# Gated trunk layer: gMLP branch, chunked HGRN2 branch, squared-ReLU feed-forward

A Trainium2 kernel in Tile, and a series of changes to it. Each change is traced through the code, then its result is given.

Weights arrive by DMA as 1024-column tiles in four `raw` buffers, and `split` turns each operand cut or summed from them into a high part `H` and a remainder `L`, so that `mm3` gets nearly full fp32 products from three matmuls per block; the gate and most `ff1` products run through `seven`, a seven-product block scheme. `norm_x` normalises the input into `hTH` and `hTL`, which feed the gMLP branch and, head by head, the HGRN2 recurrence, whose decays are built by radix-4 products in `hgrn_head`. Both branches are gated into `mixH` and `mixL`, projected, added to `x2`, normalised by `norm_to_T`, and sent through the feed-forward, whose last product accumulates in eight PSUM banks. The reciprocal root is formed on GpSimd by `rstd_of` with `ALU.pow`, from statistics that ScalarE sums through `accum_out` or VectorE forms with `bn_aggr`. Tile generates the waits for the tiles that instructions read and write, and a slot is reused once every accessor of its earlier tile has finished.

## The reference

~~~python
import jax, jax.numpy as jnp
from jax import lax
import numpy as np
D_MODEL = 1024
BATCH = 1
SEQ = 512
DEPTH = 1
CHUNK = 64
EPS = 1e-6
GMLP_BLOCK = 128
GMLP_GROUPS = 4
GMLP_GROUP_DIM = 128
GMLP_WIDTH = GMLP_GROUPS * GMLP_GROUP_DIM
HG_HEADS = 8
HG_DK = 128
HG_DV = D_MODEL // HG_HEADS
HG_WIDTH = HG_HEADS * HG_DK
HG_VWIDTH = HG_HEADS * HG_DV
N_BRANCH = 2
D_FF = 4 * D_MODEL
IN_SPLITS = (GMLP_WIDTH, GMLP_WIDTH, HG_WIDTH, HG_WIDTH, HG_VWIDTH, HG_VWIDTH, D_MODEL, D_MODEL)
IN_COLS = sum(IN_SPLITS)
kernel_name = "hybrid_gmlp_hgrn2_gated_trunk"
def rmsnorm(x, g):
    xf = x.astype(jnp.float32)
    y = xf * lax.rsqrt(jnp.mean(xf * xf, axis=-1, keepdims=True) + EPS)
    return (y * g.astype(jnp.float32)).astype(x.dtype)
def layernorm(x, g, b):
    xf = x.astype(jnp.float32)
    mu = jnp.mean(xf, axis=-1, keepdims=True)
    xc = xf - mu
    y = xc * lax.rsqrt(jnp.mean(xc * xc, axis=-1, keepdims=True) + EPS)
    return (y * g.astype(jnp.float32) + b.astype(jnp.float32)).astype(x.dtype)
def chunk_causal_mask(n):
    c = jnp.arange(n) // CHUNK
    return c[None, :] <= c[:, None]
def gmlp_branch(zu, zv, ln_g, ln_b, w_s, b_s):
    B, S, _ = zu.shape
    nb = S // GMLP_BLOCK
    u = jax.nn.gelu(zu, approximate=False)
    v = layernorm(jax.nn.gelu(zv, approximate=False), ln_g, ln_b)
    v = v.reshape(B, nb, GMLP_BLOCK, GMLP_GROUPS, GMLP_GROUP_DIM)
    w = jnp.where(chunk_causal_mask(GMLP_BLOCK)[None], w_s, 0).astype(v.dtype)
    mixed = jnp.einsum('gqp,bnpgc->bnqgc', w, v) + b_s.T.astype(v.dtype)[None, None, :, :, None]
    return u * mixed.reshape(B, S, GMLP_WIDTH)
def hgrn2_lower_bounds(lb_param):
    p = jax.nn.softmax(lb_param.astype(jnp.float32), axis=0)
    return jnp.cumsum(p, axis=0) - p[0]
def hgrn2_chunkwise(q, k, v, log_f):
    B, S, H, DK = q.shape
    DV = v.shape[-1]
    nc = S // CHUNK
    def to_chunks(t):
        return t.reshape(B, nc, CHUNK, H, t.shape[-1]).transpose(1, 0, 3, 2, 4)
    tri = jnp.tril(jnp.ones((CHUNK, CHUNK), dtype=bool))[:, :, None]
    def step(state, inp):
        qb, kb, vb, gb = inp
        cum = jnp.cumsum(gb, axis=2)
        o_inter = jnp.einsum('bhtk,bhkv->bhtv', qb * jnp.exp(cum), state)
        rel = cum[:, :, :, None, :] - cum[:, :, None, :, :]
        decay = jnp.exp(jnp.where(tri, rel, -jnp.inf))
        scores = jnp.einsum('bhtk,bhsk,bhtsk->bhts', qb, kb, decay)
        o_intra = jnp.einsum('bhts,bhsv->bhtv', scores, vb)
        last = cum[:, :, -1:, :]
        k_dec = kb * jnp.exp(last - cum)
        state = state * jnp.exp(last[:, :, 0, :])[..., None] + jnp.einsum('bhsk,bhsv->bhkv', k_dec, vb)
        return state, o_inter + o_intra
    state0 = jnp.zeros((B, H, DK, DV), jnp.float32)
    _, out = lax.scan(step, state0, (to_chunks(q), to_chunks(k), to_chunks(v), to_chunks(log_f)))
    return out.transpose(1, 0, 3, 2, 4).reshape(B, S, H, DV)
def hgrn2_branch(zq, zf, zi, zo, lb, layer_idx, norm_g):
    B, S, _ = zq.shape
    dt = zq.dtype
    zf32 = zf.astype(jnp.float32)
    if layer_idx == 0:
        log_f = jax.nn.log_sigmoid(zf32)
        k = jax.nn.sigmoid(-zf32)
    else:
        f = lb[None, None, :] + (1.0 - lb[None, None, :]) * jax.nn.sigmoid(zf32)
        log_f = jnp.log(f)
        k = 1.0 - f
    q = jax.nn.silu(zq.astype(jnp.float32))
    heads = lambda t, d: t.reshape(B, S, HG_HEADS, d)
    o = hgrn2_chunkwise(heads(q, HG_DK), heads(k, HG_DK),
                        heads(zi.astype(jnp.float32), HG_DV), heads(log_f, HG_DK))
    o = rmsnorm(o, norm_g) * jax.nn.silu(heads(zo.astype(jnp.float32), HG_DV))
    return o.reshape(B, S, HG_VWIDTH).astype(dt)
def setup_inputs(seed: int = 0) -> dict:
    key = jax.random.key(seed)
    ks = jax.random.split(key, 16)
    n = jax.random.normal
    f32 = jnp.float32
    return {
        "x": n(ks[0], (BATCH, SEQ, D_MODEL), f32),
        "w_in": n(ks[1], (DEPTH, D_MODEL, IN_COLS), f32) * D_MODEL ** -0.5,
        "gmlp_ln_g": 1.0 + 0.05 * n(ks[2], (DEPTH, GMLP_WIDTH), f32),
        "gmlp_ln_b": 0.02 * n(ks[3], (DEPTH, GMLP_WIDTH), f32),
        "gmlp_ws": n(ks[4], (DEPTH, GMLP_GROUPS, GMLP_BLOCK, GMLP_BLOCK), f32) * GMLP_BLOCK ** -0.5,
        "gmlp_bs": 1.0 + 0.05 * n(ks[5], (DEPTH, GMLP_GROUPS, GMLP_BLOCK), f32),
        "w_up_a": n(ks[6], (DEPTH, GMLP_WIDTH, D_MODEL), f32) * GMLP_WIDTH ** -0.5,
        "hg_lb": 0.5 * n(ks[7], (DEPTH, HG_WIDTH), f32),
        "hg_norm_g": 1.0 + 0.05 * n(ks[8], (DEPTH, HG_DV), f32),
        "w_up_b": n(ks[9], (DEPTH, HG_VWIDTH, D_MODEL), f32) * HG_VWIDTH ** -0.5,
        "w_out": n(ks[10], (DEPTH, D_MODEL, D_MODEL), f32) * D_MODEL ** -0.5,
        "norm_mix": 1.0 + 0.05 * n(ks[11], (DEPTH, D_MODEL), f32),
        "norm_ffn": 1.0 + 0.05 * n(ks[12], (DEPTH, D_MODEL), f32),
        "w_ff1": n(ks[13], (DEPTH, D_MODEL, D_FF), f32) * D_MODEL ** -0.5,
        "w_ff2": n(ks[14], (DEPTH, D_FF, D_MODEL), f32) * (0.5 * D_FF ** -0.5),
        "final_norm": 1.0 + 0.05 * n(ks[15], (D_MODEL,), f32),
    }
def reference(x, w_in, gmlp_ln_g, gmlp_ln_b, gmlp_ws, gmlp_bs, w_up_a, hg_lb, hg_norm_g,
              w_up_b, w_out, norm_mix, norm_ffn, w_ff1, w_ff2, final_norm):
    split_points = [int(s) for s in np.cumsum(IN_SPLITS)[:-1]]
    lower_bounds = hgrn2_lower_bounds(hg_lb)
    for l in range(DEPTH):
        h = rmsnorm(x, norm_mix[l])
        proj = h @ w_in[l]
        zu, zv, zq, zf, zi, zo, g_a, g_b = jnp.split(proj, split_points, axis=-1)
        y_a = gmlp_branch(zu, zv, gmlp_ln_g[l], gmlp_ln_b[l], gmlp_ws[l], gmlp_bs[l]) @ w_up_a[l]
        y_b = hgrn2_branch(zq, zf, zi, zo, lower_bounds[l], l, hg_norm_g[l]) @ w_up_b[l]
        mix = jax.nn.sigmoid(g_a) * y_a + jax.nn.sigmoid(g_b) * y_b
        x = x + mix @ w_out[l]
        h = rmsnorm(x, norm_ffn[l])
        x = x + jnp.square(jax.nn.relu(h @ w_ff1[l])) @ w_ff2[l]
    return rmsnorm(x, final_norm)
_drawn_inputs = setup_inputs
def setup_inputs(seed=0):
    import zlib
    import numpy as np
    out = dict(_drawn_inputs(seed))
    spreads = {}
    factors = {'gmlp_ln_g': 4.155,
     'gmlp_ln_b': 22.903,
     'gmlp_bs': 3.518,
     'hg_norm_g': 3.74,
     'norm_ffn': 3.98}
    for name, (base, spread) in spreads.items():
        noise = np.random.default_rng([zlib.crc32(name.encode()), seed]).standard_normal(out[name].shape)
        drawn = base * np.exp(spread * noise) if base else spread * noise
        out[name] = __import__('jax').numpy.asarray(drawn.astype(out[name].dtype))
    for name, factor in factors.items():
        out[name] = (out[name] * factor).astype(out[name].dtype)
    return out
~~~

## The kernel

This version passes the check below.

~~~python
from contextlib import ExitStack
import concourse.bass as bass
import concourse.tile as tile
from concourse import mybir
from concourse.masks import make_identity
from concourse._compat import with_exitstack
F32 = mybir.dt.float32
F32R = mybir.dt.float32r
I32 = mybir.dt.int32
AF = mybir.ActivationFunctionType
ALU = mybir.AluOpType
AX = mybir.AxisListType
P = 128
S = 512
D = 1024
NT = S // P
KD = D // P
EPS = 1e-6
NOPER = 9
NPLAIN = 4
NTAIL = 3
WARM = 4
GW = 512
NG = 4
NH = 8
DFF = 4096
NF = DFF // P
RADIX = [1, 4, 16]
PAIRS = [(1, 1), (2, 1), (3, 1), (2, 2), (3, 2), (3, 3)]
SELF = [(0, 0), (1, 0), (2, 0), (3, 0)]
ZU, ZV, ZQ, ZF, ZI, ZO, GA, GB = 0, 512, 1024, 2048, 3072, 4096, 5120, 6144
def _plan():
    names = []
    for g in range(2):
        names += [("tok", ZV + 256 * g, k) for k in (0, 1)]
    names += [("chan", ZU + 128 * g) for g in range(4)]
    for r in range(4):
        names += [("tok", ZI + 256 * r, k) for k in (0, 1)]
        for h in (2 * r, 2 * r + 1):
            names += [("chan", ZF + 128 * h), ("chan", ZQ + 128 * h)]
    for g in range(4):
        names += [("tok", ZO + 256 * g, k) for k in (0, 1)]
    names += [("upa", d) for d in range(4)]
    names += [("chan", GA + 128 * d) for d in range(8)]
    names += [("chan", GB + 128 * d) for d in range(8)]
    names += [("upb", d) for d in range(8)]
    for hf in range(2):
        names += [("out", hf, k) for k in range(4)]
    names += [("ff1", f) for f in range(NF)]
    names += [("ff2", f) for f in range(NF)]
    return names
@with_exitstack
def trunk_kernel(ctx: ExitStack, tc: tile.TileContext, A: dict, out: bass.AP):
    nc = tc.nc
    plan = _plan()
    index = {n: i for i, n in enumerate(plan)}
    cst = ctx.enter_context(tc.tile_pool(name="cst", bufs=1))
    wp = ctx.enter_context(tc.tile_pool(name="wp", bufs=1))
    ps = ctx.enter_context(tc.tile_pool(name="ps", bufs=1, space=bass.MemoryType.PSUM))
    def wraw(*name):
        i = index[name]
        raw = wp.tile([P, 1024], F32, tag="raw", bufs=4, name=f"raw{i}")
        nc.sync.dma_start(raw, A["w"][i])
        return raw
    def split(src, H, L):
        nc.scalar.activation(H, src, AF.Copy)
        nc.vector.tensor_tensor(L, src, H.bitcast(F32), ALU.subtract)
    def operand(src):
        H = wp.tile([P, S], F32R, tag="WH", bufs=NOPER, name="WH")
        L = wp.tile([P, S], F32R, tag="WL", bufs=NOPER, name="WL")
        split(src, H, L)
        return H, L
    def wload(*name):
        raw = wraw(*name)
        return operand(raw[:, :S]), operand(raw[:, S:])
    def blk(W, k, n=P):
        c, o = divmod(k * n, S)
        return W[c][0][:, o:o + n], W[c][1][:, o:o + n]
    def mm3(acc, pairs):
        n = len(pairs)
        for i, ((ah, al), (bh, bl)) in enumerate(pairs):
            nc.tensor.matmul(acc, ah, bh, start=i == 0, stop=False)
            nc.tensor.matmul(acc, ah, bl, start=False, stop=False)
            nc.tensor.matmul(acc, al, bh, start=False, stop=i == n - 1)
    def seven(nameA, nameB, rhs, pool, psum, dst):
        ra, rb = wraw(*nameA), wraw(*nameB)
        a11, a12, a21, a22 = ra[:, :S], ra[:, S:], rb[:, :S], rb[:, S:]
        s1, s2, s3, s4 = (wp.tile([P, S], F32, tag="S", bufs=4, name=f"s{i}") for i in range(4))
        def bank(tag, bufs, pool):
            t = pool.tile([P, S], F32, tag=tag, bufs=bufs, name="prod")
            return t[:, :256], t[:, 256:]
        p1, p6 = bank("ab", 4, psum)
        p5, p3 = bank("acc", 2, ps)
        p7, p4 = bank("ab", 4, psum)
        p2, _ = bank("hm", 2, ps)
        u2 = pool.tile([P, 256], F32, tag="u2", bufs=2, name="u2")
        u3 = pool.tile([P, 256], F32, tag="u3", bufs=2, name="u3")
        add = lambda o, x, y: nc.vector.tensor_tensor(o, x, y, ALU.add)
        def product(acc, src, i):
            W = operand(src)
            mm3(acc, [((W[0][:, k * P:(k + 1) * P], W[1][:, k * P:(k + 1) * P]),
                       (rhs[i][0][:, k, :], rhs[i][1][:, k, :])) for k in range(4)])
        nc.gpsimd.tensor_tensor(s1, a21, a22, ALU.add)
        nc.vector.tensor_tensor(s2, s1, a11, ALU.subtract)
        nc.gpsimd.tensor_tensor(s3, a11, a21, ALU.subtract)
        nc.vector.tensor_tensor(s4, a12, s2, ALU.subtract)
        (c11, c12), (c21, c22) = dst
        product(p1, a11, "11")
        u1 = pool.tile([P, 256], F32, tag="u1", bufs=2, name="u1")
        nc.scalar.copy(u1, p1)
        product(p6, s2, "t2")
        add(u2, u1, p6)
        product(p2, a12, "21")
        add(c11, u1, p2)
        product(p5, s1, "t1")
        product(p3, s4, "22")
        add(c12, u2, p5)
        add(c12, c12, p3)
        product(p7, s3, "t3")
        add(u3, u2, p7)
        add(c22, u3, p5)
        product(p4, a22, "t4")
        add(c21, u3, p4)
    def frames_operands(pool, H, L, tmp):
        q = {f"{j + 1}{l + 1}": (H[:, 4 * j:4 * j + 4, 256 * l:256 * l + 256],
                                 L[:, 4 * j:4 * j + 4, 256 * l:256 * l + 256])
             for j in range(2) for l in range(2)}
        x = dict(zip(q, tmp))
        for n in ("11", "21", "12", "22"):
            eng = nc.gpsimd if n[1] == "1" else nc.vector
            eng.tensor_tensor(x[n], q[n][0].bitcast(F32), q[n][1].bitcast(F32), ALU.add)
        out = {n: q[n] for n in ("11", "21", "22")}
        out["t3"] = q["12"]
        for n in ("t1", "t2", "t4"):
            out[n] = tuple(pool.tile([P, 4, 256], F32R, name=f"{n}{p}") for p in "HL")
        t1, t2, t3, t4 = x["11"], x["22"], x["12"], x["21"]
        nc.vector.tensor_tensor(t1, x["12"], x["11"], ALU.subtract)
        split(t1, *out["t1"])
        nc.vector.tensor_tensor(t3, x["22"], x["12"], ALU.subtract)
        nc.vector.tensor_tensor(t2, x["22"], t1, ALU.subtract)
        split(t2, *out["t2"])
        split(t3, *out["t3"])
        nc.vector.tensor_tensor(t4, x["21"], t2, ALU.subtract)
        split(t4, *out["t4"])
        return out
    ident = cst.tile([P, P], F32, name="ident")
    make_identity(nc, ident)
    neghalf = cst.tile([P, 8], F32, name="neghalf")
    nc.gpsimd.memset(neghalf, -0.5)
    ones = cst.tile([1, P], F32, name="ones")
    nc.gpsimd.memset(ones, 1.0)
    def gain(pool, psum, name):
        row = pool.tile([1, D], F32, tag="grow", bufs=1, name=f"row_{name}")
        nc.sync.dma_start(row, A[name].rearrange("(o n) -> o n", o=1))
        halves = []
        for i in range(2):
            pg = psum.tile([P, S], F32, tag="gain", bufs=2, name=f"g{i}_{name}")
            nc.tensor.matmul(pg, ones, row[:, i * S:(i + 1) * S], start=True, stop=True)
            halves.append(pg)
        return halves
    hng = cst.tile([P, 1], F32, name="hng")
    def rstd_of(pool, ms, n, eps, tag):
        r = pool.tile([P, n], F32, tag=f"rs_{tag}", bufs=2, name=f"rs_{tag}")
        nc.gpsimd.tensor_scalar(r, ms, eps, None, ALU.add)
        r2 = pool.tile([P, n], F32, tag=f"rr_{tag}", bufs=2, name=f"rr_{tag}")
        nc.gpsimd.tensor_tensor(r2, r, neghalf[:, :n], ALU.pow)
        return r2
    def rstd_of_halves(pool, ms, tag):
        e = pool.tile([P, 1], F32, tag=f"re_{tag}", bufs=2, name=f"re_{tag}")
        nc.gpsimd.tensor_scalar(e, ms[:, 0:1], EPS, None, ALU.add)
        return rstd_of(pool, ms[:, 1:2], 1, e, tag)
    def mean_square(junk, x, ms):
        nc.scalar.activation(junk, x, AF.Square, scale=D ** -0.5, accum_out=ms)
    def norm_to_T(pool, x_t, t, ssq, g, TH, TL):
        r = rstd_of_halves(pool, ssq, "n")
        xn = pool.tile([P, D], F32, tag="xn", bufs=2, name="xn")
        for half in range(2):
            hs = slice(half * S, (half + 1) * S)
            nc.vector.scalar_tensor_tensor(xn[:, hs], x_t[:, hs], r, g[half], ALU.mult, ALU.mult)
            pt = ps.tile([P, 4, P], F32, tag="hm", bufs=2, name="pt")
            for k in range(4):
                kk = 4 * half + k
                nc.tensor.transpose(pt[:, k, :], xn[:, kk * P:(kk + 1) * P], ident)
            dh = TH[:, 4 * half:4 * half + 4, t * P:(t + 1) * P]
            dl = TL[:, 4 * half:4 * half + 4, t * P:(t + 1) * P]
            split(pt, dh, dl)
    right = ExitStack()
    pr = right.enter_context(tc.tile_pool(name="pr", bufs=1, side="right"))
    o_n = pr.tile([P, NT, D], F32, name="o_n")
    right2 = ExitStack()
    ph = right2.enter_context(tc.tile_pool(name="ph", bufs=1, side="right"))
    hTH = ph.tile([P, KD, S], F32R, name="hTH")
    hTL = ph.tile([P, KD, S], F32R, name="hTL")
    right3 = ExitStack()
    pya = right3.enter_context(tc.tile_pool(name="pya", bufs=1, side="right"))
    yaH = pya.tile([P, NG, S], F32R, name="yaH")
    yaL = pya.tile([P, NG, S], F32R, name="yaL")
    left = ExitStack()
    gp = left.enter_context(tc.tile_pool(name="gp", bufs=1, side="left", reuse_waits="tile"))
    px_stack = ExitStack()
    px = px_stack.enter_context(tc.tile_pool(name="px", bufs=1, side="left", reuse_waits="tile"))
    ps_x = px_stack.enter_context(tc.tile_pool(name="ps_x", bufs=1, space=bass.MemoryType.PSUM))
    x_ts = []
    def load_x(t):
        x_t = px.tile([P, D], F32, tag="x_t", bufs=4, name=f"x_t{t}")
        nc.sync.dma_start(x_t, A["x"][t * P:(t + 1) * P, :])
        x_ts.append(x_t)
    def norm_x(t):
        junk = px.tile([P, D], F32, tag="junk", bufs=1, name="junk")
        ssq = px.tile([P, 1], F32, tag="ssq", bufs=2, name="ssq")
        mean_square(junk, x_ts[t], ssq)
        xg = px.tile([P, D], F32, tag="xg", bufs=2, name="xg")
        for half in range(2):
            hs = slice(half * S, (half + 1) * S)
            nc.vector.tensor_tensor(xg[:, hs], x_ts[t][:, hs], gbc[half], ALU.mult)
        r = rstd_of(px, ssq, 1, EPS, "n")
        dr = px.tile([P, P], F32, tag="dr", bufs=2, name="dr")
        nc.vector.tensor_scalar(dr, ident, r, None, ALU.mult)
        for half in range(2):
            pt = ps.tile([P, 4, P], F32, tag="hm", bufs=2, name="pt")
            for k in range(4):
                kk = 4 * half + k
                nc.tensor.matmul(pt[:, k, :], xg[:, kk * P:(kk + 1) * P], dr, start=True, stop=True)
            split(pt, hTH[:, 4 * half:4 * half + 4, t * P:(t + 1) * P],
                  hTL[:, 4 * half:4 * half + 4, t * P:(t + 1) * P])
    gbc = gain(px, ps_x, "norm_mix")
    load_x(0)
    load_x(1)
    warm = ps.tile([P, NT, P], F32, tag="hm", bufs=2, name="warm")
    for i in range(WARM):
        nc.tensor.matmul(warm[:, i % NT, :], ident, ident, start=True, stop=True)
    def chan_proj(name):
        W = wload("chan", name)
        acc = ps.tile([P, S], F32, tag="acc", bufs=2, name="acc")
        mm3(acc, [(blk(W, k), (hTH[:, k, :], hTL[:, k, :])) for k in range(KD)])
        return acc
    def tok_pair(W, tp):
        acc = ps.tile([P, 2, 256], F32, tag="acc", bufs=2, name="acc")
        for j in range(2):
            tt = slice((2 * tp + j) * P, (2 * tp + j + 1) * P)
            mm3(acc[:, j, :], [
                ((hTH[:, k, tt], hTL[:, k, tt]), blk(W[k // 4], k % 4, 256))
                for k in range(KD)
            ])
        return acc
    def tok_proj(c0, evac):
        W = [wload("tok", c0, k) for k in (0, 1)]
        for tp in range(2):
            evac(tp, tok_pair(W, tp))
    v = gp.tile([P, NT, GW], F32, name="v")
    norm_x(0)
    norm_x(1)
    WV = [[wload("tok", ZV, k) for k in (0, 1)]]
    load_x(2)
    load_x(3)
    WV.append([wload("tok", ZV + 256, k) for k in (0, 1)])
    wsT = gp.tile([P, NG, P], F32, name="wsT")
    nc.sync.dma_start(wsT[0:64, :, :], A["wsT"][0:64, :, :])
    nc.sync.dma_start(wsT[64:128, :, 64:128], A["wsT"][64:128, :, 64:128])
    nc.gpsimd.memset(wsT[64:128, :, 0:64], 0.0)
    lng = gp.tile([P, GW], F32, name="lng")
    nc.sync.dma_start(lng, A["gmlp_ln_g"].partition_broadcast(P))
    lnb = gp.tile([P, GW], F32, name="lnb")
    nc.sync.dma_start(lnb, A["gmlp_ln_b"].partition_broadcast(P))
    bs = gp.tile([P, NG * P], F32, name="bs")
    nc.sync.dma_start(bs, A["gmlp_bs"].partition_broadcast(P))
    for tp in range(2):
        if tp == 1:
            norm_x(2)
            norm_x(3)
        for g in range(2):
            nc.scalar.activation(v[:, 2 * tp:2 * tp + 2, g * 256:(g + 1) * 256],
                                 tok_pair(WV[g], tp), AF.Gelu)
    px_stack.close()
    for t in range(NT):
        stt6 = gp.tile([P, 6], F32, tag="bn6", bufs=2, name="bn6")
        nc.vector.bn_stats(stt6, v[:, t, :])
        mv = gp.tile([P, 2], F32, tag="mv", bufs=2, name="mv")
        nc.vector.bn_aggr(mv, stt6)
        r = rstd_of(gp, mv[:, 1:2], 1, EPS, "l")
        nc.vector.tensor_scalar(v[:, t, :], v[:, t, :], mv[:, 0:1], r, ALU.subtract, ALU.mult)
        nc.vector.tensor_tensor(v[:, t, :], v[:, t, :], lng, ALU.mult)
        nc.vector.tensor_tensor(v[:, t, :], v[:, t, :], lnb, ALU.add)
    for g in range(NG):
        zu = chan_proj(ZU + 128 * g)
        u = gp.tile([P, S], F32, tag="u", bufs=2, name="u")
        nc.scalar.activation(u, zu, AF.Gelu)
        pm = ps.tile([P, NT, P], F32, tag="hm", bufs=2, name="pm")
        for n in range(NT):
            nc.tensor.matmul(pm[:, n, :], v[:, n, g * P:(g + 1) * P], wsT[:, g, :], start=True, stop=True)
        m = gp.tile([P, NT, P], F32, tag="m", bufs=2, name="m")
        nc.vector.tensor_tensor(m, pm, bs[:, None, g * P:(g + 1) * P].broadcast_to([P, NT, P]), ALU.add)
        y = gp.tile([P, S], F32, tag="y", bufs=2, name="y")
        nc.vector.tensor_tensor(y, m.rearrange("p n q -> p (n q)"), u, ALU.mult)
        split(y, yaH[:, g, :], yaL[:, g, :])
    left.close()
    left = ExitStack()
    pz = left.enter_context(tc.tile_pool(name="pz", bufs=1, side="left", reuse_waits="tile"))
    left2 = ExitStack()
    hg = left2.enter_context(tc.tile_pool(name="hg", bufs=1, side="left", reuse_waits="tile"))
    ps_sc = left2.enter_context(tc.tile_pool(name="ps_sc", bufs=1, space=bass.MemoryType.PSUM))
    nc.sync.dma_start(hng, A["hg_norm_g"].rearrange("o v -> v o"))
    mask = []
    for lv, b in enumerate(RADIX):
        m = hg.tile([P, 320 if b == 1 else 384], I32, name=f"mask{b}")
        nc.sync.dma_start(m, A[f"mask{b}"])
        mask.append(m)
    scores = [hg.tile([P, NT, P], F32, name=f"scores{i}") for i in range(2)]
    for sc in scores:
        nc.gpsimd.memset(sc, 0.0)
    def proj_round(r):
        V = hg.tile([P, NT, 256], F32, tag="V", bufs=2, name=f"V{r}")
        def evac_v(tp, acc):
            nc.scalar.copy(V[:, 2 * tp:2 * tp + 2, :], acc)
        tok_proj(ZI + 256 * r, evac_v)
        heads = []
        for h in (2 * r, 2 * r + 1):
            zf = chan_proj(ZF + 128 * h)
            F = hg.tile([P, S], F32, tag="F", bufs=3, name=f"F{h}")
            K = hg.tile([P, S], F32, tag="K", bufs=3, name=f"K{h}")
            nc.scalar.activation(F, zf, AF.Sigmoid)
            nc.scalar.activation(K, zf, AF.Sigmoid, scale=-1.0)
            zq = chan_proj(ZQ + 128 * h)
            QX = hg.tile([P, S // 4, 11, 1], F32, tag="QX1", bufs=2, name=f"QX1_{h}")
            sq = hg.tile([P, S], F32, tag="sq", bufs=2, name=f"sq{h}")
            nc.scalar.activation(sq, zq, AF.Sigmoid)
            nc.vector.tensor_tensor(QX[:, :, 7:11, 0], zq.rearrange("p (g i) -> p g i", i=4),
                                    sq.rearrange("p (g i) -> p g i", i=4), ALU.mult)
            heads.append((h, F, K, QX))
        return V, heads
    def hgrn_head(V, h, F, K, QX):
        hc = slice((h % 2) * P, (h % 2 + 1) * P)
        sc = scores[h % 2]
        nc.vector.tensor_tensor(QX[:, :, 0:4, 0], QX[:, :, 7:11, 0],
                                F.rearrange("p (g i) -> p g i", i=4), ALU.mult)
        T = F
        for lv, b in enumerate(RADIX):
            G, g = S // (4 * b), P // (4 * b)
            nx = 6 + 4 * (b == 1)
            T4 = T[:, :4 * G].rearrange("p (g i) -> p g i", i=4)
            def bc(t, n=G, b=b):
                return t[:, :, None].broadcast_to([P, n, b])
            nc.vector.tensor_tensor(QX[:, :, 4:6, :], QX[:, :, 2:4, :],
                                    T4[:, :, 1:3, None].broadcast_to([P, G, 2, b]), ALU.mult)
            nc.vector.tensor_tensor(QX[:, :, 6, :], QX[:, :, 5, :], bc(T4[:, :, 1]), ALU.mult)
            per = 1 if b == 1 else 2
            for t0 in range(0, NT, per):
                sp = ps_sc.tile([P, 512], F32, tag="sp", bufs=4, name=f"sp{h}_{b}_{t0}")
                w = nx * 32
                for j in range(per):
                    t = t0 + j
                    nc.tensor.matmul(
                        sp[:, j * w:(j + 1) * w].rearrange("p (g c) -> p g c", g=g),
                        K[:, t * P:(t + 1) * P],
                        QX[:, t * g:(t + 1) * g, 1:1 + nx, :].rearrange("p g x b -> p g (x b)"),
                        start=True, stop=True)
                spv = sp[:, :per * w].rearrange("p (g x b) -> p g x b", x=nx, b=b)
                mv = mask[lv].rearrange("p (g x b) -> p g x b", x=nx, b=b)
                scv = sc[:, t0:t0 + per, :].rearrange("p t (g i b) -> p (t g) i b", i=4, b=b)
                parts = [(0, 3, 1), (3, 2, 2), (5, 1, 3)] + ([(6, 4, 0)] if b == 1 else [])
                for x0, n, i0 in parts:
                    nc.vector.copy_predicated(scv[:, :, i0:i0 + n, :], mv[:, :, x0:x0 + n, :],
                                              spv[:, :, x0:x0 + n, :])
            b4 = 4 * b
            if b < 16:
                QN = hg.tile([P, S // (4 * b4), 7, b4], F32, tag=f"QX{b4}", bufs=2, name=f"QX{b4}_{h}")
                qn = QN[:, :, 0:4, :].rearrange("p g i (j b) -> p g i j b", b=b)
                n4 = 4
            else:
                QN = hg.tile([P, S], F32, tag="Q64", bufs=2, name=f"Q64_{h}")
                qn = QN.rearrange("p (g i j b) -> p g i j b", i=1, j=4, b=b)
                n4 = 1
            def grp(x, n4=n4):
                return x.rearrange("p (g i) b -> p g i b", i=n4)
            nc.gpsimd.tensor_copy(qn[:, :, :, 0, :], grp(QX[:, :, 0, :]))
            for j, x in ((1, 1), (2, 4), (3, 6)):
                nc.vector.tensor_tensor(qn[:, :, :, j, :], grp(QX[:, :, x, :]), grp(bc(T4[:, :, 0])), ALU.mult)
            U = hg.tile([P, G, 2], F32, tag=f"U{b}", bufs=2, name=f"U{b}_{h}")
            Tn = hg.tile([P, G], F32, tag=f"T{b}", bufs=2, name=f"T{b}_{h}")
            nc.vector.tensor_tensor(U[:, :, 1], T4[:, :, 2], T4[:, :, 3], ALU.mult)
            nc.vector.tensor_tensor(U[:, :, 0], T4[:, :, 1], U[:, :, 1], ALU.mult)
            nc.vector.tensor_tensor(Tn, T4[:, :, 0], U[:, :, 0], ALU.mult)
            kv = K.rearrange("p (g i b) -> p g i b", i=4, b=b)
            nc.vector.tensor_tensor(kv[:, :, 0:2, :], kv[:, :, 0:2, :],
                                    U[:, :, :, None].broadcast_to([P, G, 2, b]), ALU.mult)
            nc.vector.tensor_tensor(kv[:, :, 2, :], kv[:, :, 2, :], bc(T4[:, :, 3]), ALU.mult)
            QX, T = QN, Tn
        Q = QX
        sp = ps_sc.tile([P, 512], F32, tag="sp", bufs=4, name=f"sp{h}_64")
        for t in range(NT):
            nc.tensor.matmul(sp[0:64, t * 64:(t + 1) * 64], K[:, t * P:t * P + 64],
                             Q[:, t * P + 64:(t + 1) * P], start=True, stop=True)
        nc.scalar.copy(sc[0:64, :, 64:128], sp[0:64, 0:256].rearrange("p (t c) -> p t c", c=64))
        T2 = T.rearrange("p (t i) -> p t i", i=2)
        qv = Q.rearrange("p (t i b) -> p t i b", i=2, b=64)
        kv = K.rearrange("p (t i b) -> p t i b", i=2, b=64)
        Tt = hg.tile([P, NT], F32, tag="Tt", bufs=2, name=f"Tt_{h}")
        nc.vector.tensor_tensor(kv[:, :, 0, :], kv[:, :, 0, :],
                                T2[:, :, 1:2].broadcast_to([P, NT, 64]), ALU.mult)
        nc.vector.tensor_tensor(qv[:, :, 1, :], qv[:, :, 1, :],
                                T2[:, :, 0:1].broadcast_to([P, NT, 64]), ALU.mult)
        nc.vector.tensor_tensor(Tt, T2[:, :, 0], T2[:, :, 1], ALU.mult)
        pk = ps.tile([P, NT, P], F32, tag="hm", bufs=2, name=f"pk{h}")
        for t in range(NT - 1):
            nc.tensor.transpose(pk[:, t, :], K[:, t * P:(t + 1) * P], ident)
        kd = hg.tile([P, NT - 1, P], F32, tag="kd", bufs=1, name=f"kd{h}")
        nc.scalar.copy(kd, pk[:, :NT - 1, :])
        pst = ps.tile([P, NT, P], F32, tag="hm", bufs=2, name=f"pst{h}")
        for t in range(NT - 1):
            nc.tensor.matmul(pst[:, t, :], kd[:, t, :], V[:, t, hc], start=True, stop=True)
        st = hg.tile([P, NT - 1, P], F32, tag="st", bufs=1, name=f"st{h}")
        nc.vector.tensor_copy(st[:, 0, :], pst[:, 0, :])
        for t in range(1, NT - 1):
            nc.vector.scalar_tensor_tensor(st[:, t, :], st[:, t - 1, :], Tt[:, t:t + 1], pst[:, t, :],
                                           ALU.mult, ALU.add)
        po = ps.tile([P, NT, P], F32, tag="hm", bufs=2, name=f"po{h}")
        ssq = hg.tile([P, NT], F32, tag="hssq", bufs=2, name=f"hssq{h}")
        junk = hg.tile([P, P], F32, tag="hjunk", bufs=2, name="hjunk")
        for t in range(NT):
            nc.tensor.matmul(po[:, t, :], sc[:, t, :], V[:, t, hc], start=True, stop=t == 0)
            if t:
                nc.tensor.matmul(po[:, t, :], Q[:, t * P:(t + 1) * P], st[:, t - 1, :],
                                 start=False, stop=True)
            nc.scalar.activation(junk, po[:, t, :], AF.Square, accum_out=ssq[:, t:t + 1])
        r = rstd_of(hg, ssq, NT, P * EPS, "h")
        for t in range(NT):
            nc.vector.tensor_scalar(o_n[:, t, h * P:(h + 1) * P], po[:, t, :], r[:, t:t + 1], P ** 0.5,
                                    ALU.mult, ALU.mult)
    cur = proj_round(0)
    for r in range(4):
        V, heads = cur
        for hd in heads:
            hgrn_head(V, *hd)
        if r < 3:
            cur = proj_round(r + 1)
    for g in range(4):
        def evac_zo(tp, acc):
            sg = pz.tile([P, 2, 256], F32, tag="sg", bufs=2, name="sg")
            nc.scalar.activation(sg, acc, AF.Sigmoid)
            nc.vector.tensor_tensor(sg, acc, sg, ALU.mult)
            ov = o_n[:, 2 * tp:2 * tp + 2, g * 256:(g + 1) * 256]
            nc.vector.tensor_tensor(ov, ov, sg, ALU.mult)
        tok_proj(ZO + 256 * g, evac_zo)
    left2.close()
    pg = left.enter_context(tc.tile_pool(name="pg", bufs=1, side="left", reuse_waits="tile"))
    part = [pg.tile([P, KD, S], F32, name=f"part{i}") for i in range(2)]
    for d in range(KD):
        if d % 2 == 0:
            UA = wload("upa", d // 2)
        acc = ps.tile([P, S], F32, tag="acc", bufs=2, name="acc")
        mm3(acc, [(blk(UA, (d % 2) * NG + k), (yaH[:, k, :], yaL[:, k, :])) for k in range(NG)])
        nc.scalar.copy(part[0][:, d, :], acc)
    right3.close()
    def onto_channels(pool, h):
        H = pool.tile([P, S], F32R, name=f"ybH{h}")
        L = pool.tile([P, S], F32R, name=f"ybL{h}")
        py = ps.tile([P, NT, P], F32, tag="hm", bufs=2, name="py")
        for t in range(NT):
            nc.tensor.transpose(py[:, t, :], o_n[:, t, h * P:(h + 1) * P], ident)
        pyf = py.rearrange("p t v -> p (t v)")
        nc.scalar.activation(H, pyf, AF.Copy, scale=hng)
        nc.vector.scalar_tensor_tensor(L, pyf, hng, H.bitcast(F32), ALU.mult, ALU.subtract)
        return H, L
    left2 = ExitStack()
    pt = left2.enter_context(tc.tile_pool(name="pt", bufs=1, side="left", reuse_waits="tile"))
    ps_g = left2.enter_context(tc.tile_pool(name="ps_g", bufs=1, space=bass.MemoryType.PSUM))
    yb = [onto_channels(pg, h) for h in range(4)]
    rhs = frames_operands(pt, hTH, hTL, [part[1][:, 2 * i:2 * i + 2, :].rearrange("p d (l t) -> p (d l) t", l=2)
                                         for i in range(4)])
    for i, c0 in enumerate((GA, GB)):
        for d in range(0, KD, 2):
            g = part[1][:, d:d + 2, :] if i else pt.tile([P, 2, S], F32, tag="ga", bufs=2, name="ga")
            seven(("chan", c0 + 128 * d), ("chan", c0 + 128 * d + 128), rhs, pt, ps_g,
                  [[g[:, m, l * 256:(l + 1) * 256] for l in range(2)] for m in range(2)])
            nc.scalar.activation(g, g, AF.Sigmoid)
            if not i:
                ua = part[0][:, d:d + 2, :]
                nc.gpsimd.tensor_tensor(ua, ua, g, ALU.mult)
    left2.close()
    right2.close()
    pyb = left.enter_context(tc.tile_pool(name="pyb", bufs=1, side="left", reuse_waits="tile"))
    yb += [onto_channels(pyb, h) for h in range(4, NH)]
    pmix = right.enter_context(tc.tile_pool(name="pmix", bufs=1, side="right", reuse_waits="tile"))
    mixH = pmix.tile([P, KD, S], F32R, name="mixH")
    mixL = pmix.tile([P, KD, S], F32R, name="mixL")
    for d in range(KD):
        UB = wload("upb", d)
        acc = ps.tile([P, S], F32, tag="acc", bufs=2, name="acc")
        mm3(acc, [(blk(UB, k), yb[k]) for k in range(KD)])
        sb = part[1][:, d, :]
        nc.vector.tensor_tensor(sb, acc, sb, ALU.mult)
        nc.vector.tensor_tensor(sb, part[0][:, d, :], sb, ALU.add)
        split(sb, mixH[:, d, :], mixL[:, d, :])
    left.close()
    gbc2 = cst.tile([P, D], F32, tag="gbc", name="g_ffn")
    nc.sync.dma_start(gbc2, A["norm_ffn"].partition_broadcast(P))
    left = ExitStack()
    pr2 = left.enter_context(tc.tile_pool(name="pr2", bufs=1, side="left", reuse_waits="tile"))
    x2 = pr2.tile([P, NT, D], F32, name="x2")
    for t in range(NT):
        nc.sync.dma_start(x2[:, t, :], A["x"][t * P:(t + 1) * P, :])
    left2 = ExitStack()
    pr3 = left2.enter_context(tc.tile_pool(name="pr3", bufs=1, side="left", reuse_waits="tile"))
    h2H = pr3.tile([P, KD, S], F32R, name="h2H")
    h2L = pr3.tile([P, KD, S], F32R, name="h2L")
    pn_stack = ExitStack()
    pn = pn_stack.enter_context(tc.tile_pool(name="pn", bufs=1, side="left", reuse_waits="tile"))
    ps_stack = ExitStack()
    ps_f = ps_stack.enter_context(tc.tile_pool(name="ps_f", bufs=1, space=bass.MemoryType.PSUM))
    ssq2 = pn.tile([P, NT, 2], F32, name="ssq2")
    for hf in range(2):
        W = [wload("out", hf, k) for k in range(4)]
        cs = slice(hf * 512, (hf + 1) * 512)
        for t in range(NT):
            acc = ps.tile([P, S], F32, tag="acc", bufs=2, name="acc")
            tt = slice(t * P, (t + 1) * P)
            mm3(acc, [((mixH[:, k, tt], mixL[:, k, tt]), blk(W[k // 2], k % 2, 512)) for k in range(KD)])
            nc.vector.tensor_tensor(x2[:, t, cs], x2[:, t, cs], acc, ALU.add)
            junk = pn.tile([P, S], F32, tag="junk", bufs=1, name="junk")
            mean_square(junk, x2[:, t, cs], ssq2[:, t, hf:hf + 1])
            if hf == 1:
                norm_to_T(pn, x2[:, t, :], t, ssq2[:, t, :], [gbc2[:, :S], gbc2[:, S:]], h2H, h2L)
    right.close()
    pn_stack.close()
    right = ExitStack()
    pa = right.enter_context(tc.tile_pool(name="pa", bufs=1, side="right", reuse_waits="tile"))
    gbc3 = cst.tile([P, D], F32, tag="gbc", name="g_fin")
    nc.sync.dma_start(gbc3, A["final_norm"].partition_broadcast(P))
    act = [pa.tile([P, S], F32, name=f"act{f}") for f in range(NF - 8)]
    late = pa.tile([P, 8, S], F32, name="act_late")
    act += [late[:, f, :] for f in range(8)]
    W = [wload("ff1", f) for f in range(NPLAIN)]
    first = [ps_f.tile([P, S], F32, tag="ab", bufs=4, name="acc") for f in range(NPLAIN)]
    for half in range(2):
        hs = slice(half * 256, (half + 1) * 256)
        for f in range(NPLAIN):
            mm3(first[f][:, hs], [(blk(W[f], k), (h2H[:, k, hs], h2L[:, k, hs])) for k in range(KD)])
    for f in range(NPLAIN):
        nc.scalar.activation(act[f], first[f], AF.Relu)
        nc.scalar.activation(act[f], act[f], AF.Square)
    right2 = ExitStack()
    pq = right2.enter_context(tc.tile_pool(name="pq", bufs=1, side="right", reuse_waits="tile"))
    rhs = frames_operands(pq, h2H, h2L, [late[:, 2 * i:2 * i + 2, :].rearrange("p d (l t) -> p (d l) t", l=2)
                                         for i in range(4)])
    for f in range(NPLAIN, NF, 2):
        seven(("ff1", f), ("ff1", f + 1), rhs, pq, ps_f,
              [[act[f + m][:, l * 256:(l + 1) * 256] for l in range(2)] for m in range(2)])
        for m in range(2):
            nc.scalar.activation(act[f + m], act[f + m], AF.Relu)
            nc.scalar.activation(act[f + m], act[f + m], AF.Square)
    ps_stack.close()
    right2.close()
    left2.close()
    pf = left.enter_context(tc.tile_pool(name="pf", bufs=1, side="left", reuse_waits="tile"))
    ps2 = left.enter_context(tc.tile_pool(name="ps2", bufs=1, space=bass.MemoryType.PSUM))
    acc2 = [[ps.tile([P, S], F32, tag=tag, bufs=2, name=f"acc2_{tag}{i}") for tag in ("acc", "hm")
             for i in range(2)],
            [ps2.tile([P, S], F32, name=f"acc2_{t}") for t in range(NT)]]
    aH, aL, W2 = {}, {}, {}
    def ff2(f, hf, t):
        wh, wl = W2[f][hf]
        tt = slice(t * P, (t + 1) * P)
        acc = acc2[hf][t]
        nc.tensor.matmul(acc, aH[f][:, tt], wh, start=f == 0, stop=False)
        nc.tensor.matmul(acc, aH[f][:, tt], wl, start=False, stop=False)
        nc.tensor.matmul(acc, aL[f][:, tt], wh, start=False, stop=f == NF - 1)
    for f in range(NF):
        aH[f], aL[f] = operand(act[f])
        W2[f] = wload("ff2", f)
        if f < NF - NTAIL:
            for t in range(NT):
                for hf in range(2):
                    ff2(f, hf, t)
    for t in range(NT):
        xg = pf.tile([P, S], F32, tag="xg", bufs=2, name="xg")
        ms = pf.tile([P, 2], F32, tag="ms", bufs=2, name="ms")
        for hf in range(2):
            for f in range(NF - NTAIL, NF):
                ff2(f, hf, t)
            cs = slice(hf * S, (hf + 1) * S)
            nc.vector.tensor_tensor(x2[:, t, cs], x2[:, t, cs], acc2[hf][t], ALU.add)
            junk = pf.tile([P, S], F32, tag="junk", bufs=2, name="junk")
            mean_square(junk, x2[:, t, cs], ms[:, hf:hf + 1])
            if hf == 0:
                nc.vector.tensor_tensor(xg, x2[:, t, cs], gbc3[:, cs], ALU.mult)
        r = rstd_of_halves(pf, ms, "f")
        xo = pf.tile([P, D], F32, tag="xo", bufs=2, name="xo")
        nc.vector.scalar_tensor_tensor(xo[:, S:], x2[:, t, S:], r, gbc3[:, S:], ALU.mult, ALU.mult)
        nc.sync.dma_start(out[t * P:(t + 1) * P, S:], xo[:, S:])
        nc.scalar.activation(xo[:, :S], xg, AF.Copy, scale=r)
        nc.scalar.dma_start(out[t * P:(t + 1) * P, :S], xo[:, :S])
    left.close()
    right.close()
def _weight_tiles(i):
    import numpy as np
    w_in = i["w_in"][0]
    def chan(w, c0, nk):
        return w[:nk * P, c0:c0 + P].reshape(nk, P, P).transpose(1, 0, 2).reshape(P, nk * P)
    def tok(w, k0, nk, c0, n):
        return w[k0:k0 + nk * P, c0:c0 + n].reshape(nk, P, n).transpose(1, 0, 2).reshape(P, nk * n)
    tiles = []
    for name in _plan():
        kind = name[0]
        if kind == "chan":
            t = chan(w_in, name[1], KD)
        elif kind == "tok":
            t = tok(w_in, name[2] * 512, 4, name[1], 256)
        elif kind == "upa":
            w = i["w_up_a"][0]
            t = np.concatenate([chan(w, (2 * name[1] + j) * P, NG) for j in range(2)], axis=1)
        elif kind == "upb":
            t = chan(i["w_up_b"][0], name[1] * P, KD)
        elif kind == "out":
            t = tok(i["w_out"][0], name[2] * 256, 2, name[1] * 512, 512)
        elif kind == "ff1":
            t = chan(i["w_ff1"][0], name[1] * P, KD)
        else:
            t = i["w_ff2"][0][name[1] * P:(name[1] + 1) * P]
        tiles.append(t)
    return np.stack(tiles)
def _mask(b, tiles):
    import numpy as np
    cols = PAIRS + (SELF if b == 1 else [])
    s = np.arange(P)
    m = np.zeros((P, tiles, P // (4 * b), len(cols), b), np.int32)
    for g in range(P // (4 * b)):
        for x, (i, d) in enumerate(cols):
            m[:, :, g, x, :] = (s // b == 4 * g + i - d)[:, None, None]
    return m.reshape(P, -1)
def kernel(**inputs):
    import numpy as _np
    import concourse.bacc as _bacc
    import concourse.tile as _tile
    from concourse import mybir as _mybir
    from concourse.bass_utils import run_bass_kernel_spmd as _run
    i = {k: _np.asarray(v) for k, v in inputs.items()}
    laid = {
        "x": i["x"][0],
        "w": _weight_tiles(i),
        "wsT": i["gmlp_ws"][0].transpose(2, 0, 1),
        "mask1": _mask(1, 1),
        "mask4": _mask(4, 2),
        "mask16": _mask(16, 2),
        "gmlp_ln_g": i["gmlp_ln_g"][0],
        "gmlp_ln_b": i["gmlp_ln_b"][0],
        "gmlp_bs": i["gmlp_bs"][0].reshape(-1),
        "hg_norm_g": i["hg_norm_g"],
        "norm_mix": i["norm_mix"][0],
        "norm_ffn": i["norm_ffn"][0],
        "final_norm": i["final_norm"],
    }
    nc = _bacc.Bacc("TRN2", target_bir_lowering=False, num_devices=1)
    arrays, aps = {}, {}
    for name, a in laid.items():
        a = _np.ascontiguousarray(a)
        arrays[f"in_{name}_dram"] = a
        aps[name] = nc.dram_tensor(f"in_{name}_dram", a.shape, _mybir.dt.from_np(a.dtype), kind="ExternalInput").ap()
    out = nc.dram_tensor("out_0_dram", (S, D), _mybir.dt.from_np(_np.dtype("float32")), kind="ExternalOutput").ap()
    with _tile.TileContext(nc, schedule_with_timeline_sim=True) as tc:
        trunk_kernel(tc, aps, out)
    r = _run(nc, [arrays], core_ids=[0])
    return r.results[0]["out_0_dram"].reshape(1, S, D)
~~~

## The check

Each version is built for the chip and then run in the instruction-level simulator with its race detector on. The run must end, and the outputs must be finite and agree with the reference within bounds. A version can fail by a data race (a PSUM bank conflict among them), a semaphore race, a deadlock, NaN or inf, wrong values, a read of memory that it has not written, or a refusal by the build. The simulator fills memory that was never written with NaN and refuses most reads of bytes that still belong to an earlier tile. Tile gives a tile its slot at its first write; tiles of one tag take their slots in the order in which the code first writes them, while other ready work may be reordered; a deadlock over slots is found when the kernel is built.

## Change 1, to the kernel above

~~~diff
--- before.py
+++ after.py
@@ -159,18 +159,20 @@
             halves.append(pg)
         return halves
     hng = cst.tile([P, 1], F32, name="hng")
-    def rstd_of(pool, ms, n, eps, tag):
+    def rstd_of(pool, ssq, n, scale, tag):
         r = pool.tile([P, n], F32, tag=f"rs_{tag}", bufs=2, name=f"rs_{tag}")
-        nc.gpsimd.tensor_scalar(r, ms, eps, None, ALU.add)
+        nc.gpsimd.tensor_scalar(r, ssq, scale, EPS, ALU.mult, ALU.add)
         r2 = pool.tile([P, n], F32, tag=f"rr_{tag}", bufs=2, name=f"rr_{tag}")
         nc.gpsimd.tensor_tensor(r2, r, neghalf[:, :n], ALU.pow)
         return r2
-    def rstd_of_halves(pool, ms, tag):
+    def rstd_of_halves(pool, ssq, tag):
         e = pool.tile([P, 1], F32, tag=f"re_{tag}", bufs=2, name=f"re_{tag}")
-        nc.gpsimd.tensor_scalar(e, ms[:, 0:1], EPS, None, ALU.add)
-        return rstd_of(pool, ms[:, 1:2], 1, e, tag)
-    def mean_square(junk, x, ms):
-        nc.scalar.activation(junk, x, AF.Square, scale=D ** -0.5, accum_out=ms)
+        nc.gpsimd.tensor_scalar(e, ssq[:, 0:1], 1.0 / D, EPS, ALU.mult, ALU.add)
+        r = pool.tile([P, 1], F32, tag=f"rs_{tag}", bufs=2, name=f"rs_{tag}")
+        nc.gpsimd.tensor_scalar(r, ssq[:, 1:2], 1.0 / D, e, ALU.mult, ALU.add)
+        r2 = pool.tile([P, 1], F32, tag=f"rr_{tag}", bufs=2, name=f"rr_{tag}")
+        nc.gpsimd.tensor_tensor(r2, r, neghalf[:, :1], ALU.pow)
+        return r2
     def norm_to_T(pool, x_t, t, ssq, g, TH, TL):
         r = rstd_of_halves(pool, ssq, "n")
         xn = pool.tile([P, D], F32, tag="xn", bufs=2, name="xn")
@@ -208,12 +210,12 @@
     def norm_x(t):
         junk = px.tile([P, D], F32, tag="junk", bufs=1, name="junk")
         ssq = px.tile([P, 1], F32, tag="ssq", bufs=2, name="ssq")
-        mean_square(junk, x_ts[t], ssq)
+        nc.scalar.activation(junk, x_ts[t], AF.Square, accum_out=ssq)
         xg = px.tile([P, D], F32, tag="xg", bufs=2, name="xg")
         for half in range(2):
             hs = slice(half * S, (half + 1) * S)
             nc.vector.tensor_tensor(xg[:, hs], x_ts[t][:, hs], gbc[half], ALU.mult)
-        r = rstd_of(px, ssq, 1, EPS, "n")
+        r = rstd_of(px, ssq, 1, 1.0 / D, "n")
         dr = px.tile([P, P], F32, tag="dr", bufs=2, name="dr")
         nc.vector.tensor_scalar(dr, ident, r, None, ALU.mult)
         for half in range(2):
@@ -277,7 +279,7 @@
         nc.vector.bn_stats(stt6, v[:, t, :])
         mv = gp.tile([P, 2], F32, tag="mv", bufs=2, name="mv")
         nc.vector.bn_aggr(mv, stt6)
-        r = rstd_of(gp, mv[:, 1:2], 1, EPS, "l")
+        r = rstd_of(gp, mv[:, 1:2], 1, 1.0, "l")
         nc.vector.tensor_scalar(v[:, t, :], v[:, t, :], mv[:, 0:1], r, ALU.subtract, ALU.mult)
         nc.vector.tensor_tensor(v[:, t, :], v[:, t, :], lng, ALU.mult)
         nc.vector.tensor_tensor(v[:, t, :], v[:, t, :], lnb, ALU.add)
@@ -422,10 +424,9 @@
                 nc.tensor.matmul(po[:, t, :], Q[:, t * P:(t + 1) * P], st[:, t - 1, :],
                                  start=False, stop=True)
             nc.scalar.activation(junk, po[:, t, :], AF.Square, accum_out=ssq[:, t:t + 1])
-        r = rstd_of(hg, ssq, NT, P * EPS, "h")
+        r = rstd_of(hg, ssq, NT, 1.0 / P, "h")
         for t in range(NT):
-            nc.vector.tensor_scalar(o_n[:, t, h * P:(h + 1) * P], po[:, t, :], r[:, t:t + 1], P ** 0.5,
-                                    ALU.mult, ALU.mult)
+            nc.vector.tensor_scalar(o_n[:, t, h * P:(h + 1) * P], po[:, t, :], r[:, t:t + 1], None, ALU.mult)
     cur = proj_round(0)
     for r in range(4):
         V, heads = cur
@@ -517,7 +518,7 @@
             mm3(acc, [((mixH[:, k, tt], mixL[:, k, tt]), blk(W[k // 2], k % 2, 512)) for k in range(KD)])
             nc.vector.tensor_tensor(x2[:, t, cs], x2[:, t, cs], acc, ALU.add)
             junk = pn.tile([P, S], F32, tag="junk", bufs=1, name="junk")
-            mean_square(junk, x2[:, t, cs], ssq2[:, t, hf:hf + 1])
+            nc.scalar.activation(junk, x2[:, t, cs], AF.Square, accum_out=ssq2[:, t, hf:hf + 1])
             if hf == 1:
                 norm_to_T(pn, x2[:, t, :], t, ssq2[:, t, :], [gbc2[:, :S], gbc2[:, S:]], h2H, h2L)
     right.close()
@@ -571,19 +572,19 @@
             for t in range(NT):
                 for hf in range(2):
                     ff2(f, hf, t)
+    ssq3 = pf.tile([P, NT, 2], F32, name="ssq3")
     for t in range(NT):
         xg = pf.tile([P, S], F32, tag="xg", bufs=2, name="xg")
-        ms = pf.tile([P, 2], F32, tag="ms", bufs=2, name="ms")
         for hf in range(2):
             for f in range(NF - NTAIL, NF):
                 ff2(f, hf, t)
             cs = slice(hf * S, (hf + 1) * S)
             nc.vector.tensor_tensor(x2[:, t, cs], x2[:, t, cs], acc2[hf][t], ALU.add)
             junk = pf.tile([P, S], F32, tag="junk", bufs=2, name="junk")
-            mean_square(junk, x2[:, t, cs], ms[:, hf:hf + 1])
+            nc.scalar.activation(junk, x2[:, t, cs], AF.Square, accum_out=ssq3[:, t, hf:hf + 1])
             if hf == 0:
                 nc.vector.tensor_tensor(xg, x2[:, t, cs], gbc3[:, cs], ALU.mult)
-        r = rstd_of_halves(pf, ms, "f")
+        r = rstd_of_halves(pf, ssq3[:, t, :], "f")
         xo = pf.tile([P, D], F32, tag="xo", bufs=2, name="xo")
         nc.vector.scalar_tensor_tensor(xo[:, S:], x2[:, t, S:], r, gbc3[:, S:], ALU.mult, ALU.mult)
         nc.sync.dma_start(out[t * P:(t + 1) * P, S:], xo[:, S:])
~~~

The change moves the division by the element count out of `mean_square` and the per-head `P ** 0.5` factor into a multiply-add inside `rstd_of` and `rstd_of_halves`, and replaces the per-iteration `ms` by one `ssq3` tile. Two things are to be checked: whether every caller's sum and `scale` give the mean plus `EPS` exactly once, and whether each `ssq3[:, t, :]` is fully written before it is read.

`norm_x` now squares the 1024 elements of a row without a scale, and `rstd_of` forms `ssq * (1.0 / D) + EPS`. `bn_aggr` leaves a variance in `mv[:, 1:2]`, which is multiplied by 1.0. A head sums 128 squares per `ssq[:, t:t + 1]`, multiplies by `1.0 / P`, adds `EPS`, and `po` is scaled by `r[:, t:t + 1]` alone, so the factor `P ** 0.5` is no longer owed. In `rstd_of_halves`, `e` is `ssq[:, 0:1] / D + EPS` and `r` adds `ssq[:, 1:2] / D`: two sums over 512 elements, each divided by 1024. Every statistic is a mean with one `EPS`, and all three former callers of `mean_square` carry the plain sum.

`ssq3` is `[P, NT, 2]`. For each `t`, `hf` 0 and 1 write its columns 0 and 1 through `accum_out`, and only then does the code call `rstd_of_halves(pf, ssq3[:, t, :], "f")`. Those two writes are tracked dependencies of the two GpSimd reads, and no other `t` touches that pair. Both columns are complete when read.

Verdict: it passes the check.

Result: the version passed the check.

## Change 2, to the kernel above

~~~diff
--- before.py
+++ after.py
@@ -166,9 +166,12 @@
         nc.gpsimd.tensor_tensor(r2, r, neghalf[:, :n], ALU.pow)
         return r2
     def rstd_of_halves(pool, ms, tag):
-        e = pool.tile([P, 1], F32, tag=f"re_{tag}", bufs=2, name=f"re_{tag}")
-        nc.gpsimd.tensor_scalar(e, ms[:, 0:1], EPS, None, ALU.add)
-        return rstd_of(pool, ms[:, 1:2], 1, e, tag)
+        e = EPS
+        for i in range(ms.shape[-1] - 1):
+            e2 = pool.tile([P, 1], F32, tag=f"re_{tag}{i}", bufs=2, name=f"re_{tag}{i}")
+            nc.gpsimd.tensor_scalar(e2, ms[:, i:i + 1], e, None, ALU.add)
+            e = e2
+        return rstd_of(pool, ms[:, ms.shape[-1] - 1:], 1, e, tag)
     def mean_square(junk, x, ms):
         nc.scalar.activation(junk, x, AF.Square, scale=D ** -0.5, accum_out=ms)
     def norm_to_T(pool, x_t, t, ssq, g, TH, TL):
~~~

The change rewrites `rstd_of_halves` as a loop that adds all columns of `ms` but the last to a running `e`, starting from `EPS`, and passes the last column to `rstd_of`. Two things are to be checked: whether `ms.shape[-1]` is the number of partial means at both callers, and whether `EPS` and each column enter the sum exactly once as `e` turns from a number into a tile.

`norm_to_T` hands over `ssq2[:, t, :]`, cut from the tile `[P, NT, 2]`, and the closing loop hands over `ms`, allocated as `[P, 2]`. Either way `ms.shape[-1]` is 2, one column per half of 512 elements, and `mean_square` has filled column 0 at `hf == 0` and column 1 at `hf == 1`. `range(ms.shape[-1] - 1)` therefore makes one trip.

On that trip `e` is the number `EPS`, and `nc.gpsimd.tensor_scalar(e2, ms[:, i:i + 1], e, None, ALU.add)` writes `ms[:, 0:1] + EPS`. Then `e` names that `[P, 1]` tile, and `rstd_of` receives `ms[:, 1:]` and adds `e` as a per-partition scalar. The total is column 0, column 1 and one `EPS`, and since `mean_square` scales by `D ** -0.5` the two columns add up to the mean over 1024.

The tile's tag becomes `re_n0` or `re_f0`, with two buffers in its own pool. Each pool sees four such calls, and a slot is written again only after the `rstd_of` instruction that reads it. The root is the reference's.

Verdict: it passes the check.

Result: the version passed the check.

## Change 3, on top of change 1

~~~diff
--- before.py
+++ after.py
@@ -159,9 +159,9 @@
             halves.append(pg)
         return halves
     hng = cst.tile([P, 1], F32, name="hng")
-    def rstd_of(pool, ssq, n, scale, tag):
+    def rstd_of(pool, ms, n, eps, tag):
         r = pool.tile([P, n], F32, tag=f"rs_{tag}", bufs=2, name=f"rs_{tag}")
-        nc.gpsimd.tensor_scalar(r, ssq, scale, EPS, ALU.mult, ALU.add)
+        nc.gpsimd.tensor_scalar(r, ms, eps, None, ALU.add)
         r2 = pool.tile([P, n], F32, tag=f"rr_{tag}", bufs=2, name=f"rr_{tag}")
         nc.gpsimd.tensor_tensor(r2, r, neghalf[:, :n], ALU.pow)
         return r2
~~~

The change makes `rstd_of` add its fourth argument to its input, in place of multiplying by that argument and adding `EPS`, and leaves its callers as they are. Two things are to be checked: whether the fourth argument at each call of `rstd_of` is the epsilon that belongs to that statistic, and whether the statistic passed in is already a mean at each call.

In the version it starts from, `rstd_of` has three callers: `norm_x` passes `1.0 / D`, the layer norm passes `1.0`, `hgrn_head` passes `1.0 / P`. `rstd_of_halves` has its own arithmetic and does not call it. The new body runs `nc.gpsimd.tensor_scalar(r, ms, eps, None, ALU.add)`, so 9.8e-4, 1 and 7.8e-3 are added where the reference adds 1e-6. The three arguments are factors, not epsilons.

In `norm_x`, `nc.scalar.activation(junk, x_ts[t], AF.Square, accum_out=ssq)` carries no scale. For 1024 standard normal entries `ssq` is about 1024, so `r` is about 1/32 where the reference has about 1. `dr` puts that factor into `hTH` and `hTL`, and every projection of those tiles shrinks by 32; GELU and the sigmoid gates are not linear, so it does not cancel.

This is met first, since the other two calls consume these projections. There the layer norm divides by the root of a small variance plus 1.0, which leaves `v` far from unit variance, and each head takes a sum of 128 squares for a mean. The branches reach `x2` wrong.

Verdict: it gives wrong values.

Result: the version gave wrong values.

~~~text
output 0 (1, 512, 1024): relative error 1.083e+00 (under 2e-2 is asked for); farthest at (0, 480, 290): 2.9903697967529297 for -2.4438281059265137
~~~

## Change 4, on top of change 1

~~~diff
--- before.py
+++ after.py
@@ -215,7 +215,7 @@
         for half in range(2):
             hs = slice(half * S, (half + 1) * S)
             nc.vector.tensor_tensor(xg[:, hs], x_ts[t][:, hs], gbc[half], ALU.mult)
-        r = rstd_of(px, ssq, 1, 1.0 / D, "n")
+        r = rstd_of(px, ssq, 1, EPS, "n")
         dr = px.tile([P, P], F32, tag="dr", bufs=2, name="dr")
         nc.vector.tensor_scalar(dr, ident, r, None, ALU.mult)
         for half in range(2):
~~~

The change passes `EPS` instead of `1.0 / D` as the fourth argument of `rstd_of` in `norm_x`. Two things are to be checked: whether that argument, as the body of `rstd_of` uses it, turns the `ssq` accumulated in `norm_x` into the mean square plus epsilon, and whether the `r` carried by `dr` gives `hTH` and `hTL` the scale of the reference's normalised rows.

`nc.scalar.activation(junk, x_ts[t], AF.Square, accum_out=ssq)` has no scale, so `ssq` is the sum of 1024 squares, about 1024 for standard normal rows. The body of `rstd_of` is `nc.gpsimd.tensor_scalar(r, ssq, scale, EPS, ALU.mult, ALU.add)`, and the fourth argument is `scale`. With `EPS` there it yields 1024 * 1e-6 + 1e-6, about 1.025e-3, where the mean square plus epsilon is about 1. The sum is divided by a million and not by 1024.

The power -0.5 of 1.025e-3 is about 31.2. `nc.vector.tensor_scalar(dr, ident, r, None, ALU.mult)` puts it on the diagonal, the matmuls against `dr` scale each token by it, and `split` stores `hTH` and `hTL` about 31 times too large.

All eight projections read those two tiles. The sigmoids of `zf`, `zo`, `GA` and `GB` are mostly driven to nearly 0 or 1, so forget factors and gates lose their values, and `V` and the positive entries of `u` grow about 31 times or more. The later norms rescale whole rows and cannot undo changed gates, so the output differs grossly.

Verdict: it gives wrong values.

Result: the version gave wrong values.

~~~text
output 0 (1, 512, 1024): relative error 1.219e+00 (under 2e-2 is asked for); farthest at (0, 306, 932): -5.127041816711426 for 1.1530131101608276
~~~
